# A change to a kernel

A Trainium2 kernel in raw Bass. Each change is traced through the code before it is run; then its result is given, and at the end why.

## The inputs

From the reference program:

~~~python
D_MODEL = 1024
BATCH = 1
SEQ = 256
DEPTH = 1
HEAD_DIM = 64
NSA_HEADS = 8
NSA_KV_GROUPS = 2
NSA_HPG = NSA_HEADS // NSA_KV_GROUPS
NSA_WIDTH = NSA_HEADS * HEAD_DIM
NSA_KV_WIDTH = NSA_KV_GROUPS * HEAD_DIM
CMP_LEN = 32
CMP_STRIDE = 16
CMP_HIDDEN = 2 * HEAD_DIM
SLC_BLOCK = 64
SLC_TOPN = 16
WINDOW = 512
MOBA_HEADS = 8
MOBA_WIDTH = MOBA_HEADS * HEAD_DIM
MOBA_BLOCK = 256
MOBA_TOPK = 3
TOTAL_HEADS = NSA_HEADS + MOBA_HEADS
Q_CHUNK = 32
RMS_EPS = 1e-6
COL_WIDTHS = (NSA_WIDTH, 6 * NSA_KV_WIDTH, 3 * NSA_HEADS, NSA_WIDTH, 3 * MOBA_WIDTH, MOBA_WIDTH, 2 * D_MODEL)
IN_COLS = NSA_WIDTH + 6 * NSA_KV_WIDTH + 3 * NSA_HEADS + NSA_WIDTH + 3 * MOBA_WIDTH + MOBA_WIDTH + 2 * D_MODEL
GRID_W = 64
CTX_LEN = 256
H_A = 8
KV_A = 2
G_A = H_A // KV_A
DH_A = 64
WINDOW_2 = 128
BLOCK = 128
BAND = BLOCK + 2 * WINDOW_2
H_B = 8
NOPE_B = 64
ROPE_B = 32
V_B = 64
Q_RANK = 384
KV_RANK = 256
MLA_SCALE = (NOPE_B + ROPE_B) ** -0.5
W_QA = H_A * DH_A
W_KA = KV_A * DH_A
def setup_inputs(seed=0):
    out = dict(first_inputs(seed))
    for name, value in second_inputs(seed + 1).items():
        if name != "x":
            out[name + "_2"] = value
    return out
def setup_inputs(seed=0):
    import zlib
    import numpy as np
    out = dict(_drawn_inputs(seed))
    spreads = {}
    factors = {'cmp_pe_k': 8.0,
     'ctx_2': 4.127,
     'b_mod_2': 8.0,
     'norm_attn_2': 8.0,
     'norm_ffn_2': 8.0,
     'sink_2': 8.0,
     'q_norm_2': 8.0,
     'kv_norm_2': 8.0,
     'w_q_up_2': 4.202}
    for name, (base, spread) in spreads.items():
        noise = np.random.default_rng([zlib.crc32(name.encode()), seed]).standard_normal(out[name].shape)
        drawn = base * np.exp(spread * noise) if base else spread * noise
        out[name] = __import__('jax').numpy.asarray(drawn.astype(out[name].dtype))
    for name, factor in factors.items():
        out[name] = (out[name] * factor).astype(out[name].dtype)
    return out
~~~

## The kernel

This version passes the check below. Parts that the changes do not touch are left out, as marked.

~~~python
from contextlib import ExitStack
import numpy as np
import concourse.bass as bass
from concourse import mybir
F32 = mybir.dt.float32
F32R = mybir.dt.float32r
ALU = mybir.AluOpType
ACT = mybir.ActivationFunctionType
AX_X = mybir.AxisListType.X
P = 128
S = 256
TOK = S // P
D = 1024
KC = D // P
HD = 64
EPS = 1e-6
FAR = 1e30
# ... lines 18 to 21 left out
CMPW = 16
LP = 16
CAUSAL = P + S
# ... lines 25 to 32 left out
EG = 4
NG = E // EG
STREAM = (["W0", "W1", "W2", "W3", "W4", "M0", "WC", "W5", "M1", "W6", "M2", "W7", "M3", "W8", "M4", "W9", "M5",
           "WA", "M6", "W10", "M7", "W11", "M8", "WB", "M9", "C0", "M10", "WO0", "M11", "WO1", "C1", "KU0",
           "X2", "X1", "X0", "QU", "KU1", "OUT0", "OUT1"]
          + [f"{m}{g}.{i}" for g in range(NG) for m in ("G", "U", "D") for i in range(4)])
N_DENSE = STREAM.index("G0.0")
WARM = 14
BUFFERS = 9
SECOND = STREAM.index("WA")
LATE = {"KU0": 0, "X2": 1, "X1": 0, "X0": 1, "QU": 0, "KU1": 1, "OUT0": 2, "OUT1": 3}
EXPERT_CYCLE = [0, 1, 4, 5, 6, 7, 2, 3, 8]
def buffer_of(n):
    if n >= N_DENSE:
        return EXPERT_CYCLE[(n - N_DENSE) % len(EXPERT_CYCLE)]
    return n % 2 if n < SECOND else LATE.get(STREAM[n], (1, 4, 0)[(n - SECOND) % 3])
BUFFER = [buffer_of(n) for n in range(len(STREAM))]
TURN = [BUFFER[:n + 1].count(BUFFER[n]) for n in range(len(STREAM))]
SPLIT = [n for n in STREAM if n in ("WA", "WB", "WO0", "WO1") or n != "W0" and n[0] in "WX" and n[1:].isdigit()]
WIDTH = {"W2": 280, "X2": 416}
SPLIT_AFTER = {"hT01": "X2", "modT2": "X2", "bF1": "X2", "hT10": "X2"}
DENSE = ["xT00", "xT01", "xT10", "xT11", "qa0", "qa1", "kvc", "kvs", "va0", "va1", "qb0", "qb1",
         "kb0", "cH", "kb1", "cT", "vb0", "cK", "vb1", "cS", "za0", "za1", "cP", "zb0", "zb1",
         "cO0", "cO1", "gA00", "gA10", "yaT0", "gA01", "yaT1", "gA11", "modT0", "wa00", "ybT0",
         "wa10", "ybT1", "wa01", "wa11", "gB00", "gB10", "cxT00", "cxT01", "cxT10", "cxT11",
         "gB01", "gB11", "wb00", "ck0", "wb10", "ck1", "wb01", "wb11", "mT00", "mT10", "mT01",
         "mT11", "modT1", "wo00", "cc0", "cc1", "wo10", "clT", "wo01", "wo11", "ckv00", "ckv01",
         "ckv10", "hT00", "hT01", "ckv11", "bG0", "bG1", "modT2", "bF1", "bF0", "hT10", "hT11",
# ... lines 61 to 71 stand in the diff
             "gB10": 8, "gB11": 9, "ck1": 10, "wb11": 11}
LAST_USE = {"W0": "qa1", "W1": "kvs", "W2": "va1", "W3": "qb1", "W4": "kb1", "W5": "vb1", "W6": "za1", "W7": "zb1",
            "W8": "gA10", "W9": "gA11", "W10": "gB10", "W11": "gB11", "WA": "wa11", "WB": "wb11", "WC": "cH",
            "C0": "ck1", "C1": "cc1", "KU0": "ckv11", "WO0": "wo10", "WO1": "wo11", "X2": "xa12", "X1": "xa11",
            "X0": "xa10", "QU": "qu11", "KU1": "xkv11", "OUT0": "ou10", "OUT1": "ou11"}
NSA, WIN, MOBA = range(3)
UNITS = [(NSA, j) for j in range(4)] + [(WIN, j) for j in range(4)] + [(MOBA, j) for j in range(4)]
ROUND_AFTER = {name: r for r, name in enumerate(
    ["qb0", "qb1", "kb0", "kb1", "vb0", "vb1", "za0", "za1", "zb0", "zb1", "gA00", "gA10", "gA01", "gA11"])}
def schedule():
    out = []
    for name in DENSE:
# ... lines 84 to 87 left out
        if name == "xT11":
# ... lines 89 to 118 left out
def build(nc, A, out):
    ctx = ExitStack()
    with ctx:
        def sem(name):
            return ctx.enter_context(nc.semaphore(name))
        placed = {}
        def sb(name, cols):
            start = max((a + 4 * n for a, n in placed.values()), default=SBUF_START)
            assert start + 4 * cols <= SBUF_END
# ... lines 128 to 133 left out
        x_sb = sb("x_sb", TOK * D)
# ... lines 135 to 137 left out
        rows = sb("rows", TOK * D)
# ... lines 139 to 155 left out
        def tiny(cols):
            a = used.get("small", 0)
            used["small"] = a + cols
            assert a + cols <= 1400
            return small[:, a:a + cols]
        def slot(name):
            b = BUFFER[STREAM.index(name)]
            if b < 2:
                return ring[:, b * SLOT:(b + 1) * SLOT]
            if b < 4:
                return parts[:, (b - 2) * SLOT:(b - 1) * SLOT]
            return {4: qk, 5: tabs, 6: mo, 7: vvc}[b][:, 0:SLOT]
        def slot_pieces(name):
            if BUFFER[STREAM.index(name)] < 8:
                return [slot(name)]
            return [zz, lat[:, 0:SLOT // 2]]
        def expert_weights(name, e):
            pieces = slot_pieces(name)
            n = EG // len(pieces)
            return pieces[e // n][:, e % n * 1024:e % n * 1024 + 1024]
        def arrived(eng, name):
            n = STREAM.index(name)
            eng.wait_ge(slot_in[BUFFER[n]], 16 * len(slot_pieces(name)) * TURN[n])
# ... lines 179 to 189 left out
        uT = turned[:, :].rearrange("p (c s) -> p c s", c=KC)
# ... lines 191 to 256 left out
        bias = [view(tabs, 3072, 512), view(vc, 3072, 512), view(vc, 3584, 512)]
        pick = view(lat, 0, 512, "p (j q) -> p j q", j=4)
        nfin = gG
        xs = view(tz, 0, 2048, "p (g c s) -> p g c s", g=2, c=KC)
# ... lines 261 to 268 left out
        nat = tiny(KC)
        nff = tiny(KC)
        modc = tiny(96)
        mc = modc.rearrange("p (v q) -> p v q", v=2)
# ... lines 273 to 276 left out
        wr = tiny(KC * 32).rearrange("p (c e) -> p c e", c=KC)
        fold = tiny(E)
        cc = tiny(2 * KC)
        ccE = tiny(2 * KC)
        csil = tiny(KC * 32).rearrange("p (c v) -> p c v", c=KC)
# ... lines 282 to 284 left out
        half = tiny(4)
# ... lines 286 to 295 left out
        scl = tiny(4 * KC).rearrange("p (i c) -> p i c", i=4)
# ... lines 297 to 306 left out
        bank = [ctx.enter_context(nc.psum_tensor(f"bank{i}", [P, 512], F32)) for i in range(8)]
        DB = [bank[i] for i in (0, 1, 3, 4, 5, 6, 7, 2)]
        MB = bank[2]
        SB = bank[3:5]
        TB = bank[5:7]
        VB = bank[7]
        OB = (VB, MB)
        S4 = (bank[3], bank[4], bank[0], bank[1])
# ... lines 315 to 317 left out
        slot_in = [sem(f"slot_in{i}") for i in range(BUFFERS)]
# ... lines 319 to 383 left out
        u_norm_even = sem("u_norm_even")
        u_norm = sem("u_norm")
        x2_ready = sem("x2_ready")
        logit_max = sem("logit_max")
# ... lines 388 to 393 stand in the diff
        e_tanh = sem("e_tanh")
        e_h = sem("e_h")
        e_turn = sem("e_turn")
        e_hT = sem("e_hT")
# ... lines 398 to 405 left out
        def D_(name):
            return DB[BANK_OF[name]]
        def filled(eng, name):
            eng.wait_ge(d_ready[BANK_OF[name]], USE_OF[name])
        def kept(eng, name):
            eng.wait_ge(d_free[BANK_OF[name]], USE_OF[name])
# ... lines 412 to 439 left out
        def leave(ins, name):
            ins.then_inc(d_free[BANK_OF[name]], 1)
# ... lines 442 to 473 left out
        def _(eng):
            stream = A["stream"]
            for t in range(TOK):
                eng.dma_start(xn[:, t, :], A["x"][t * P:(t + 1) * P, :]).then_inc(x_in[t], 16)
            for n, name in enumerate(STREAM):
                b = BUFFER[n]
                before = [k for k in range(n) if BUFFER[k] == b]
                if n >= N_DENSE and b == 4 and before[-1] < N_DENSE:
# ... lines 482 to 487 stand in the diff
                elif b in (2, 3):
                    filled(eng, LAST_USE[SPLIT[-1]])
                elif b == 5:
                    eng.wait_ge(u_scores, 32)
                elif b == 8:
                    filled(eng, "ou11")
                elif b >= 6:
                    eng.wait_ge(u_pv, 8)
# ... lines 496 to 502 stand in the diff
                    for h in range(2):
                        eng.dma_start(both[0][:, :, h], both[1][:, :, h]).then_inc((slot_in[b], last_in)[h], 16)
                if name == "W2":
                    eng.dma_start(tabs[:, 0:8 * CAUSAL], A["nsa_table"]).then_inc(nsa_table_in, 16)
                    eng.dma_start(tabs[:, 3072:3584], A["mod_bias"][:, 0:512]).then_inc(bias_in[0], 16)
                if name == "W9":
                    kept(eng, "cO1")
                    eng.dma_start(cn, A["ctx"].rearrange("(t p) d -> p t d", p=P)).then_inc(ctx_in, 16)
                    eng.dma_start(post, A["norm_post"].to_broadcast([P, D])).then_inc(post_in, 16)
# ... lines 512 to 519 left out
        def _(eng):
# ... lines 521 to 528 left out
            def copy(dst, src, name=None, scale=1.0):
                ins = act.activation(dst, src, ACT.Copy, scale=scale)
                if name:
                    leave(ins, name)
# ... lines 533 to 539 left out
            for t in range(TOK):
                eng.wait_ge(x_in[t], 16)
                sum_squares(xn[:, t, :], t, pt[:, 0:D])
# ... lines 543 to 546 left out
            def turned_mod(name, dst, add, mult):
                filled(eng, name)
                t = int(name[-2])
                for c in range(4):
                    k = 4 + c
                    ins = act.activation(dst[:, k, t * P:(t + 1) * P], D_(name)[:, c * P:(c + 1) * P], ACT.Identity,
                                         bias=add[:, k:k + 1], scale=mult[:, k:k + 1])
                leave(ins, name)
            def soften(u):
                eng.wait_ge(u_neg, u + 1)
                if u < 16:
                    act.activation(soft_at[u % 4], soft_at[u % 4], ACT.Exp, bias=nm2[:, u:u + 1],
# ... lines 559 to 561 left out
                    act.activation(sk2[:, u:u + 1], sink[:, h:h + 1], ACT.Exp, bias=nm2[:, u:u + 1]).then_inc(u_sink, 1)
                else:
                    eng.wait_ge(u_turn, u - 3)
                    act.activation(soft_at[u % 4], score_bank(u)[:, :], ACT.Exp, bias=nm2[:, u:u + 1], scale=MLA_SCALE,
                                   accum_out=sm2[:, u:u + 1]).then_inc(u_exp, 1)
            for kind, n in SCHEDULE:
                if kind == "split":
# ... lines 569 to 574 left out
                    copy(quarter(weight_parts, name, q), quarter(slot(name), name, q)).then_inc(split_a, 1)
                elif kind == "score":
                    u = n
                    eng.wait_ge(maxed, u + 1)
                    for b in range(2):
                        for q in range(TOK):
                            k = spn[:, u % 2, b, P * q:P + S * q]
                            ins = act.activation(k, k, ACT.Exp, bias=nm[:, u % 2, 2 * b + q:2 * b + q + 1],
# ... lines 583 to 593 left out
                elif kind == "dense":
                    name = n
                    if name in ("xT00", "xT01"):
# ... lines 597 to 600 left out
                        for c in range(4 * h, 4 * h + 4):
                            ins = act.activation(u32[:, c, 0:P], D_(name)[:, (c - 4 * h) * P:(c - 4 * h + 1) * P], ACT.Copy,
                                                 scale=gcol[:, c:c + 1])
                        leave(ins, name)
                    elif name == "xT11":
# ... lines 606 to 618 left out
                    elif name in ("va0", "va1"):
# ... lines 620 to 623 left out
                        if t == 1:
                            eng.wait_ge(const_in, 16 * (len(constants) + 1))
                            act.activation(ccE, cc, ACT.Tanh, scale=0.5).then_inc(cond_tanh, 1)
# ... lines 627 to 646 left out
                    elif name == "cT":
                        kept(eng, name)
                        act.activation(cE, cH, ACT.Tanh, scale=0.5).then_inc(c_act, 1)
# ... lines 650 to 665 left out
                    elif name in ("cxT01", "cxT11"):
                        turned_mod(name, hcT, mc[:, 1, 0:8], scl[:, 1, :])
                    elif name in ("hT01", "hT11"):
                        turned_mod(name, hfull, mc[:, 0, 0:8], scl[:, 0, :])
# ... lines 670 to 681 left out
                    elif name[:2] == "wo":
# ... lines 683 to 685 left out
                        if h == 1:
                            kept(eng, f"wo{t}0")
                            kept(eng, name)
                            sum_squares(rn[:, t, :], 4 + t, sp[:, 0:D])
                            if t == 0:
                                eng.wait_ge(x1_ready, 1)
                                sum_squares(xn[:, 0, :], 8, sp[:, 0:D])
                    elif name[:2] in ("bG", "bF"):
                        filled(eng, name)
                        h = int(name[2])
                        copy((gG if name[1] == "G" else gF)[:, 512 * h:512 * h + 512], D_(name)[:, :], name)
# ... lines 697 to 719 left out
                    elif name[:3] in ("ckv", "xkv"):
# ... lines 721 to 725 left out
                        leave(copy(vm[:, tk, 4 * h:4 * h + 4, :], src[:, :, 64:128]), name)
                        if name == "ckv11":
                            eng.wait_ge(x1_ready, 2)
                            sum_squares(xn[:, 1, :], 9, sp[:, 0:D])
# ... lines 730 to 748 left out
            def chosen(src, g):
                for c in range(4):
                    ins = act.activation(xs[:, g % 2, c, :], src[:, c * P:(c + 1) * P], ACT.Identity,
                                         bias=mc[:, 0, 24 + c:25 + c], scale=scl[:, 2, c:c + 1])
                return ins
            def soft(t):
                eng.wait_ge(logit_max, t + 1)
                leave(act.activation(aff[:, t, :], D_(f"ls{t}")[:, 0:E], ACT.Exp, bias=rst[:, t:t + 1],
                                     accum_out=rst[:, 2 + t:3 + t]), f"ls{t}")
            for name in TAIL:
                if name[:2] == "ou":
                    t, h = int(name[2]), int(name[3])
                    if name == "ou11":
                        soft(0)
                    eng.wait_ge(x2_ready, 2 * t + h + 1)
                    sum_squares(xn[:, t, 512 * h:512 * h + 512], 14 + t if h else t, sp[:, 0:512])
                elif name in ("rT01", "rT11"):
                    turned_mod(name, uT, mc[:, 0, 24:32], scl[:, 2, :])
                    if name == "rT11":
# ... lines 768 to 776 stand in the diff
                    eng.wait_ge(e_h, g)
                act.activation(hE, bank[0][:, :], ACT.Tanh, scale=0.5).then_inc(e_tanh, 1)
                if g == 0:
                    eng.wait_ge(side_turn, 1)
                    copy(ohT[:, 0:2, :], bank[2][:, :].rearrange("p (g s) -> p g s", g=2)).then_inc(side_a, 1)
                if g < NG - 1:
                    eng.wait_ge(side_turn, g + 2)
                    chosen(bank[2], g + 1).then_inc(side_a, 1)
                eng.wait_ge(e_turn, g + 1)
                copy(hT, bank[0][:, :], scale=0.5).then_inc(e_hT, 1)
            for n, (h, t) in enumerate((h, t) for h in range(2) for t in range(TOK)):
                eng.wait_ge(e_out, NG + n)
                sum_squares(bank[4 + 2 * t + h][:, :], 4 * h + t, sp[:, 0:512])
        @block.gpsimd
        def _(eng):
            pool = nc.gpsimd
            pool.memset(half[:, 2:3], -0.5)
# ... lines 794 to 800 left out
            for n, (k, w) in enumerate([(0, 1), (1, 1), (2, 2), (6, 2), (4, 1), (8, 1), (5, 1), (9, 1), (10, 2), (12, 2),
# ... lines 802 to 808 left out
                pool.tensor_tensor(rs[:, k:k + w], ss[:, k:k + w], half[:, 2:3].to_broadcast([P, w]), ALU.pow)\
                    .then_inc(roots, 1)
                if n == 1:
                    eng.wait_ge(blocks_ready, 2)
                    pool.memset(view(vc, 512, 512), 0.0).then_inc(zeroed, 1)
                    both = [t_.rearrange("p (a b) -> p a b", a=4) for t_ in (tabs[:, 0:8 * CAUSAL], A["moba_table"])]
                    for i in range(2):
                        eng.wait_ge(masked, 6 + 2 * i)
                        eng.dma_start(both[0][:, i::2], both[1][:, i::2]).then_inc(moba_table_in[i], 16)
# ... lines 818 to 825 left out
        def _(eng):
            pe_ = nc.tensor
            def begin(name):
                if USE_OF[name] >= 2:
                    eng.wait_ge(d_free[BANK_OF[name]], USE_OF[name] - 1)
                return D_(name)
            def turn(dst, src, n=P, m=P):
                return pe_.transpose(dst, src, ident[0:n, 0:n])
            def turn_tiles(name, src, cols=P):
                o = begin(name)
                for c in range(4):
                    ins = turn(o[:, c * P:(c + 1) * P], src[:, c * P:(c + 1) * P])
                ins.then_inc(d_ready[BANK_OF[name]], 1)
            def product(o, lhs, rhs, chunks):
                for c in range(chunks):
                    ins = pe_.matmul(o, lhs(c), rhs(c), start=(c == 0), stop=(c == chunks - 1))
                return ins
            def parts_product(name, outs_, lhs, rhs, chunks, quarter=0, last=False):
                k = SPLIT.index(name)
                for i, o in enumerate(outs_):
                    for c in range(chunks):
                        if not last and i == 0 and c % 2 == 0:
                            eng.wait_ge(split_v, 4 * k + quarter + c // 2 + 1)
                        for n, (a, b) in enumerate(((0, 0), (0, 1), (1, 0))):
                            ins = pe_.matmul(o, lhs(a, c, i), rhs(b, c, i), start=(c == 0 and n == 0),
                                             stop=(c == chunks - 1 and n == 2))
                        if last and i == len(outs_) - 1 and c % 2 == 1 and c < chunks - 1:
                            ins.then_inc(part_used, 1)
                return ins
            split_weights = [weight_parts[:, a * SLOT:a * SLOT + SLOT].rearrange("p (c n) -> p c n", c=KC) for a in range(2)]
            def turned_products(name, sl, col, last):
                w, u = split_weights, (uhigh, xlow)
                return parts_product(sl, [D_(name)[:, 0:S], D_(name)[:, S:2 * S]],
                                     lambda a, c, i: w[a][:, c, col + P * i:col + P * i + P], lambda b, c, i: u[b][:, c, :],
                                     KC, 0, last)
            def split_rows(name, sl, t, low, last, width=512):
                w, u = split_weights, (uhigh, low)
                return parts_product(sl, [D_(name)[:, 0:width]], lambda a, c, i: u[a][:, c, t * P:(t + 1) * P],
                                     lambda b, c, i: w[b][:, c, 0:width], KC, 0, last)
            def rows_product(name, w, col, width, t, src, dst=0, chunks=KC):
                return product(D_(name)[:, dst:dst + width], lambda c: src[:, c, t * P:(t + 1) * P],
                               lambda c: w[:, c, col:col + width], chunks)
            def weights(name, chunks, width):
                return slot(name)[:, 0:chunks * width].rearrange("p (c n) -> p c n", c=chunks)
            def done(ins, name):
                ins.then_inc(d_ready[BANK_OF[name]], 1)
            def first_queries(name, col):
                w = weights("W0", KC, 512)
                for i in range(2):
                    for c in range(KC):
# ... lines 876 to 878 left out
                        ins = pe_.matmul(D_(name)[:, S * i:S * i + S], w[:, c, col + P * i:col + P * i + P], u32[:, c, :],
                                         start=(c == 0), stop=(c == KC - 1))
# ... lines 881 to 884 left out
            def dense(name):
# ... lines 886 to 892 left out
                elif name in ("qa0", "qa1", "qb0", "qb1", "kb0", "kb1"):
                    i = int(name[2])
                    begin(name)
# ... lines 896 to 1214 left out
            def logits(t):
# ... lines 1216 to 1218 left out
                begin(name)
                for c in range(KC):
# ... lines 1221 to 1223 left out
                done(ins, name)
            def logit_sums(t):
                name = f"ls{t}"
                kept(eng, f"lg{t}")
                begin(name)
                done(pe_.matmul(D_(name)[:, 0:E], partial[:, t, :], fold, start=True, stop=True), name)
            def tail(name):
                if name[:3] == "ou1":
                    t, h = int(name[2]), int(name[3])
                    begin(name)
                    w = weights(f"OUT{h}", KC, 512)
                    for c in range(KC):
                        if name == "ou11" and c == 4:
                            logits(0)
                        if name == "ou11" and c == 6:
                            logit_sums(0)
                        ins = pe_.matmul(D_(name)[:, :], oT[:, c, t * P:(t + 1) * P], w[:, c, :], start=(c == 0),
                                         stop=(c == KC - 1))
                    done(ins, name)
                elif name[:2] == "rT":
                    t, h = int(name[2]), int(name[3])
                    eng.wait_ge(normed, 7 + 2 * t + h)
                    turn_tiles(name, rn[:, t, 512 * h:512 * h + 512])
                elif name == "lg1":
                    logits(1)
                elif name == "ls1":
                    logit_sums(1)
                elif name == "afT":
                    eng.wait_ge(aff_ready, 2)
                    begin(name)
                    for t in range(TOK):
                        ins = turn(D_(name)[0:E, t * P:(t + 1) * P], aff[:, t, :])
                    done(ins, name)
                    unread(WARM)
                elif name == "slT":
                    eng.wait_ge(slots_ready, 1)
                    begin(name)
# ... lines 1261 to 1273 stand in the diff
                return ins
            def first_output(h, first, last):
                name = f"ou0{h}"
                if first == 0:
                    arrived(eng, f"OUT{h}")
                    eng.wait_ge(u_exp, 30)
                    begin(name)
                w = weights(f"OUT{h}", KC, 512)
                for c in range(first, last):
                    eng.wait_ge(u_out, c + 1)
                    ins = pe_.matmul(D_(name)[:, :], oT[:, c, 0:P], w[:, c, :], start=(c == 0), stop=(c == KC - 1))
                if last == KC:
                    done(ins, name)
# ... lines 1287 to 1298 left out
                    first_output(0, 0, 4)
                unit_turn(2 * s - 2)
                unit_turn(2 * s - 1)
            first_output(0, 4, 6)
            pair_pv(7, range(4))
# ... lines 1304 to 1320 stand in the diff
                            c = 2 * i + k
# ... lines 1322 to 1327 stand in the diff
                    eng.wait_ge(e_y2, g)
                if g == 0:
                    eng.wait_ge(oh_ready, 3)
                    for i in range(2):
                        for k in range(2):
                            for t in range(TOK):
                                a = (2 * i + k) * P
                                ins = turn(bank[2 + i][:, k * S + t * P:k * S + (t + 1) * P], ohv[:, t, a:a + P])
                    ins.then_inc(side_turn, 1)
                    eng.wait_ge(side_a, 1)
                    eng.wait_ge(side_v, 1)
# ... lines 1339 to 1345 stand in the diff
                    ins = turn(bank[0][:, i * P:(i + 1) * P], hA[:, i * P:(i + 1) * P])
                ins.then_inc(e_turn, 1)
                eng.wait_ge(e_hT, g + 1)
                if g < NG - 1:
                    eng.wait_ge(side_a, g + 2)
# ... lines 1351 to 1356 stand in the diff
                            eng.wait_ge(last_in, 16)
                        for e in range(EG):
                            ins = pe_.matmul(bank[2 + h][32 * e:32 * e + 32, :], hT[:, i * P + 32 * e:i * P + 32 * e + 32],
                                             w[e][:, 512 * h:512 * h + 512], start=(i == 0), stop=(i == 3),
# ... lines 1361 to 1364 left out
                if g == 0:
                    eng.wait_ge(x2_ready, 2 * TOK)
                    for h in range(2):
                        for t in range(TOK):
                            pe_.matmul(bank[4 + 2 * t + h][:, :], ident[:, :], xn[:, t, 512 * h:512 * h + 512],
                                       start=True, stop=False)
                for h in range(2):
                    eng.wait_ge((e_y, e_y2)[h], g + 1)
                    for t in range(TOK):
                        ins = pe_.matmul(bank[4 + 2 * t + h][:, :], ohT[:, g, t * P:(t + 1) * P],
# ... lines 1375 to 1378 left out
        def _(eng):
# ... lines 1380 to 1386 left out
            def mean_root(k, w, width, n_squares):
                eng.wait_ge(squares, n_squares)
                dve.tensor_scalar(ss[:, k:k + w], ss[:, k:k + w], 1.0 / width, EPS, ALU.mult, ALU.add).then_inc(means, 1)
                n_mean[0] += 1
                eng.wait_ge(roots, n_mean[0])
            def first_half(k, n_squares):
                eng.wait_ge(squares, n_squares)
                own(dve.tensor_scalar(ss[:, k:k + 1], ss[:, k:k + 1], 1.0 / D, EPS, ALU.mult, ALU.add))
            def half_root(k, k_first, n_squares):
                eng.wait_ge(squares, n_squares)
                dve.scalar_tensor_tensor(ss[:, k:k + 1], ss[:, k:k + 1], 1.0 / D, ss[:, k_first:k_first + 1],
                                         ALU.mult, ALU.add).then_inc(means, 1)
                n_mean[0] += 1
                eng.wait_ge(roots, n_mean[0])
            def turned_mod(name, dst, add, mult):
                filled(eng, name)
                t, h = int(name[-2]), int(name[-1])
                for c in range(4):
                    k = 4 * h + c
                    o, i = dst[:, k, t * P:(t + 1) * P], D_(name)[:, c * P:(c + 1) * P]
                    if add is None:
                        ins = dve.tensor_scalar(o, i, mult[:, k:k + 1], None, ALU.mult)
                    else:
                        ins = dve.tensor_scalar(o, i, mult[:, k:k + 1], add[:, k:k + 1], ALU.mult, ALU.add)
                leave(ins, name)
            def normalise(t, k, n_squares, dst=rn):
                mean_root(k + t, 1, D, n_squares)
                dve.tensor_scalar(dst[:, t, :], xn[:, t, :], rs[:, k + t:k + t + 1], None, ALU.mult).then_inc(normed, 1)
            def block1_norm(t):
                mean_root(4 + t, 1, D, 5 + 2 * t)
                eng.wait_ge(post_in, 16)
                own(dve.scalar_tensor_tensor(rn[:, t, :], rn[:, t, :], rs[:, 4 + t:5 + t], post, ALU.mult, ALU.mult))
                dve.tensor_tensor(xn[:, t, :], xn[:, t, :], rn[:, t, :], ALU.add).then_inc(x1_ready, 1)
                eng.wait_ge(x1_ready, t + 1)
            def rotate(x, t, heads, n, at):
# ... lines 1422 to 1433 left out
                return dve.tensor_tensor(x, a, b, ALU.add)
# ... lines 1435 to 1438 left out
            def late_x(t):
# ... lines 1440 to 1446 left out
                dve.tensor_scalar(ss[:, i:i + 1], ss[:, i:i + 1], 1.0 / QR, EPS, ALU.mult, ALU.add)
                dve.tensor_scalar(ss[:, i + 1:i + 2], ss[:, i + 1:i + 2], 1.0 / KVR, EPS, ALU.mult, ALU.add)\
# ... lines 1449 to 1532 left out
            def unit_sum(u):
                eng.wait_ge(u_exp, u + 1)
                if u < 16:
                    eng.wait_ge(u_sink, u + 1)
                    dve.tensor_tensor(sm2[:, u:u + 1], sm2[:, u:u + 1], sk2[:, u:u + 1], ALU.add).then_inc(u_summed, 1)
# ... lines 1538 to 1545 left out
            for kind, n in SCHEDULE:
# ... lines 1547 to 1569 left out
                elif kind == "mod":
                    if n % 4 == 3:
                        eng.wait_ge(mod_used, n + 1)
                        eng.wait_ge(bias_in[min(n // 4, 1)], 16)
                        dve.tensor_tensor(mod[:, n // 4, :], MB[:, :], bias[n // 4], ALU.add).then_inc(mod_kept, 1)
# ... lines 1575 to 1590 left out
                elif kind == "dense":
# ... lines 1592 to 1705 left out
                    elif name[:2] == "wb":
# ... lines 1707 to 1713 left out
                        dve.tensor_tensor(m, m, e, ALU.add).then_inc(m_ready, 1)
# ... lines 1715 to 1748 left out
                    elif name[:2] == "hT":
                        t, h = int(name[2]), int(name[3])
                        c, q = slice(4 * h, 4 * h + 4), slice(t * P, (t + 1) * P)
                        if h == 0:
                            turned_mod(name, hfull, mc[:, 0, 0:8], scl[:, 0, :])
# ... lines 1754 to 1766 left out
                    elif name == "kwT":
                        filled(eng, name)
                        leave(dve.tensor_copy(kwin, D_(name)[:, :]), name)
                        dve.tensor_copy(xv.rearrange("p (t d) -> p t d", t=TOK), px[:, :, VA:VA + P])
                    elif name[:2] in ("lq", "lk"):
# ... lines 1772 to 1774 left out
                        leave(dve.tensor_tensor(dst[:, :, t * P:(t + 1) * P],
# ... lines 1776 to 1781 left out
                    elif name[:2] in ("qm", "kx", "kc") and int(name[2]) % 2 == 1:
                        filled(eng, name)
                        leave(dve.tensor_copy(mla_turned(name), D_(name)[0:QK, :].rearrange("p (h s) -> p h s", h=2)),
# ... lines 1785 to 1795 left out
            def chosen(src, g):
                for i in range(4):
                    c = 4 + i
                    ins = dve.tensor_scalar(xs[:, g % 2, c, :], src[:, i * P:(i + 1) * P], scl[:, 2, c:c + 1],
                                            mc[:, 0, 24 + c:25 + c], ALU.mult, ALU.add)
                return ins
            def partial_logits(t):
                filled(eng, f"lg{t}")
                leave(dve.tensor_copy(partial[:, t, :], D_(f"lg{t}")[:, 0:P]), f"lg{t}")
# ... lines 1805 to 1811 left out
            own(dve.tensor_tensor(fold, ident[:, 0:E], ident[:, 32:32 + E], ALU.add))
            for i in range(2, 4):
                own(dve.tensor_tensor(fold, fold, ident[:, 32 * i:32 * i + E], ALU.add))
            for name in TAIL:
                if name == "ou11":
                    partial_logits(0)
                    softened(0)
                if name[:2] == "ou":
# ... lines 1820 to 1825 left out
                    leave(dve.tensor_tensor(r, D_(name)[:, :], gG[:, 512 * h:512 * h + 512], ALU.mult), name)
                    kept(eng, name)
                    dve.tensor_tensor(x, x, r, ALU.add).then_inc(x2_ready, 1)
# ... lines 1829 to 1834 left out
                elif name in ("rT00", "rT10"):
                    turned_mod(name, uT, mc[:, 0, 24:32], scl[:, 2, :])
                elif name == "lg1":
                    partial_logits(1)
                elif name == "ls1":
                    softened(1)
                elif name == "afT":
                    dve.memset(zer[0:E], 0.0)
                    filled(eng, name)
                    leave(dve.tensor_copy(affT[0:E], D_(name)[0:E, 0:S]), name)
# ... lines 1845 to 1852 left out
                    own(dve.tensor_tensor_scan(cum[0:E], msk[0:E], zer[0:E], 0.0, ALU.add, ALU.add))
                    dve.tensor_tensor(cum[0:E], cum[0:E], msk[0:E], ALU.mult).then_inc(slots_ready, 1)
                elif name == "slT":
                    filled(eng, name)
                    leave(dve.tensor_copy(slt, D_(name)[:, 0:2 * E].rearrange("p (t e) -> p t e", t=TOK)), name)
                    kept(eng, name)
                    for lo, n_ in ((0, EG), (EG, E - EG)):
                        for t in range(TOK):
# ... lines 1861 to 1869 stand in the diff
                                                oh[:, t, :].rearrange("p (e s) -> p e s", e=E), bc(aff[:, t, :], CAP), ALU.mult)
                    ins.then_inc(oh_ready, 1)
            for g in range(NG):
                eng.wait_ge(e_tanh, g + 1)
                own(dve.scalar_tensor_tensor(hA, hE, 1.0, bank[0][:, :], ALU.add, ALU.mult))
                experts_done(eng, "U", g)
                dve.tensor_tensor(hA, hA, bank[1][:, :], ALU.mult).then_inc(e_h, 1)
                if g == 0:
                    eng.wait_ge(side_turn, 1)
                    dve.tensor_copy(ohT[:, 2:4, :], bank[3][:, :].rearrange("p (g s) -> p g s", g=2)).then_inc(side_v, 1)
                if g < NG - 1:
                    eng.wait_ge(side_turn, g + 2)
                    chosen(bank[3], g + 1).then_inc(side_v, 1)
# ... lines 1883 to 1885 left out
                dve.tensor_tensor(yE[:, 0:512], bank[2][:, :], gF[:, 0:512], ALU.mult).then_inc(e_y, 1)
                experts_done(eng, "D", g)
                dve.tensor_tensor(yE[:, 512:1024], bank[3][:, :], gF[:, 512:1024], ALU.mult).then_inc(e_y2, 1)
            def final_mean(t):
                eng.wait_ge(squares, 19 + t)
                dve.scalar_tensor_tensor(ss[:, 4 + t:5 + t], ss[:, 4 + t:5 + t], 1.0 / D, ss[:, t:t + 1],
                                         ALU.mult, ALU.add).then_inc(means, 1)
            def final_rows(t, h):
                cols = slice(512 * h, 512 * h + 512)
                dve.scalar_tensor_tensor(xn[:, t, cols], bank[4 + 2 * t + h][:, :], rs[:, 4 + t:5 + t], nfin[:, cols],
# ... lines 1896 to 1907 left out
def shape_tables():
# ... lines 1909 to 1921 left out
    bias = np.full((P, 2, 4, 2, CMPW), -FAR, np.float32)
    mask = np.zeros((P, 2, 4, 2, CMPW), np.float32)
    for t in range(2):
        for j in range(4):
            for g in range(2):
                d = cd[t * P:(t + 1) * P]
                bias[:, t, j, g, :N_CMP] = np.where(d >= 0, -np.float32(slopes[0::2][4 * g + j]) * d, -FAR)
# ... lines 1929 to 1941 left out
    return {
        "ident": np.eye(P, dtype=np.float32), "nsa_table": table(slopes[0::2]), "moba_table": table(slopes[1::2]),
        "cmp_bias": bias.reshape(P, -1), "cmp_mask": mask.reshape(P, -1), "window_mask": win.reshape(P, -1),
        "rope": rope, "iota": np.tile(np.arange(1, CAP + 1, dtype=np.float32), (P, 1)),
    }
def chunks(w):
    return w.reshape(-1, P, w.shape[1]).transpose(1, 0, 2)
def stream_of(a):
# ... lines 1950 to 1964 left out
    out_rows = np.concatenate([pair, np.arange(512, D)])
# ... lines 1966 to 1968 left out
    flat = {n: chunks(p).reshape(P, -1) for n, p in parts.items()}
    for n, width in WIDTH.items():
        flat[n] = np.pad(chunks(parts[n]), ((0, 0), (0, 0), (0, 512 - width))).reshape(P, -1)
    for n in ("WA", "WB"):
        flat[n] = chunks(parts[n]).reshape(P, 4, 2, 512).transpose(0, 2, 1, 3).reshape(P, -1)
    flat["WC"] = np.concatenate([chunks(a[f"cmp_w1_{k}"][0].reshape(-1, P)).reshape(P, -1) for k in "kv"], 1)
    wm = chunks(a["w_mod_2"][0])
    for n in range(12):
        flat[f"M{n}"] = wm[:, 2 * (n % 4):2 * (n % 4) + 2, 2048 * (n // 4):2048 * (n // 4) + 2048].reshape(P, -1)
    out = np.zeros((len(STREAM), P, SLOT), np.float32)
    for g in range(NG):
        for m, src in (("G", "w_gate_2"), ("U", "w_up_2"), ("D", "w_down_2")):
            e = a[src][0][EG * g:EG * g + EG]
            e = e.reshape(EG, -1, P, e.shape[2]).transpose(2, 0, 1, 3)
            for i in range(4):
                flat[f"{m}{g}.{i}"] = (e[:, :, 2 * i:2 * i + 2] if m != "D" else e[:, :, i]).reshape(P, -1)
    for n, name in enumerate(STREAM):
# ... lines 1986 to 2017 left out
~~~

## The check

Each version is built for the chip and then run in the instruction-level simulator with its race detector on. The run must end, and the outputs must be finite and agree with the reference within bounds. A version can fail by a data race, a semaphore race, a deadlock, NaN or inf, wrong values, a read of memory that it has not written, or a refusal by the build. The simulator fills memory that was never written with NaN and refuses most reads of bytes that still belong to an earlier tile.

## Change 1, to the kernel above

~~~diff
--- before.py
+++ after.py
@@ -61,11 +61,13 @@
          "kc0", "kc1", "kc3", "xa02", "kc2", "xa12", "xa01", "xa11", "xa00", "lq0", "lq1",
          "xa10", "lk0", "lk1", "qu00", "qu01", "xkv00", "xkv01", "qwT0", "qu10", "qwT1", "kwT",
          "qu11", "xkv10", "xkv11", "qm0", "qm1", "qm2", "qm3", "kx0", "kx1", "kx2", "kx3"]
-TAIL = ["ou00", "ou01", "ou10", "rT00", "rT01", "ou11", "rT10", "rT11", "lg1", "ls1", "afT", "slT", "gx0", "gx1"]
-ROUTER = {"xT10": 2, "xT11": 3, "rT00": 2, "rT01": 3, "rT10": 4, "rT11": 5, "lg0": 6, "ls0": 7, "lg1": 6, "ls1": 7}
+TAIL = ["ou00", "ou01", "ou10", "rT00", "rT01", "ou11", "rT10", "rT11", "lg1", "ls1", "afT", "slT", "gx0", "gx1", "gx2", "gx3",
+        "gx4", "gx5", "gx6", "gx7"]
+ROUTER = {"xT10": 2, "xT11": 3, "rT00": 2, "rT01": 3, "rT10": 4, "rT11": 5, "lg0": 6, "ls0": 7, "lg1": 6, "ls1": 7,
+          **{f"gx{c}": 2 + c % 4 for c in range(KC)}}
 GROUPS = [name for name in DENSE + TAIL if name not in ROUTER]
 BANK_OF = {name: n % 2 for n, name in enumerate(GROUPS)} | ROUTER
-assert BANK_OF["gx0"] == 0 and BANK_OF["gx1"] == 1
+REUSED = STREAM[N_DENSE + len(EXPERT_CYCLE)]
 ORDER = DENSE + ["lg0", "ls0"] + TAIL
 USE_OF = {name: sum(BANK_OF[m] == BANK_OF[name] for m in ORDER[:n + 1]) for n, name in enumerate(ORDER)}
 MOD_AFTER = {"qb1": 0, "cT": 1, "za0": 2, "za1": 3, "cO1": 4, "gA11": 5, "wa10": 6, "wa11": 7,
@@ -388,6 +390,8 @@
         aff_ready = sem("aff_ready")
         slots_ready = sem("slots_ready")
         oh_ready = sem("oh_ready")
+        half_used = sem("half_used")
+        half_in = sem("half_in")
         side_turn = sem("side_turn")
         side_a = sem("side_a")
         side_v = sem("side_v")
@@ -482,6 +486,10 @@
                     filled(eng, "kx2")
                     filled(eng, "kx3")
                 elif before:
+                    if name == REUSED:
+                        eng.wait_ge(half_used, 1)
+                        both = [t_.rearrange("p (e h n) -> p e h n", e=EG, h=2) for t_ in (slot(name), stream[n, :, :])]
+                        eng.dma_start(both[0][:, :, 0], both[1][:, :, 0]).then_inc(half_in, 16)
                     released(eng, STREAM[before[-1]])
                 elif b == 4:
                     eng.wait_ge(scores, len(UNITS))
@@ -496,7 +504,9 @@
                 pieces = slot_pieces(name)
                 for i, piece in enumerate(pieces):
                     w = SLOT // len(pieces)
-                    if name != STREAM[-1]:
+                    if name == REUSED:
+                        eng.dma_start(both[0][:, :, 1], both[1][:, :, 1]).then_inc(slot_in[b], 16)
+                    elif name != STREAM[-1]:
                         eng.dma_start(piece, stream[n, :, i * w:(i + 1) * w]).then_inc(slot_in[b], 16)
                 if name == STREAM[-1]:
                     both = [t_.rearrange("p (e h n) -> p e h n", e=EG, h=2) for t_ in (slot(name), stream[n, :, :])]
@@ -768,9 +778,11 @@
                         eng.dma_start(nfin, A["norm_final"].to_broadcast([P, D])).then_inc(fin_in, 16)
                 elif name == "ls1":
                     soft(1)
-                elif name == "gx0":
+                elif name[:2] == "gx" and int(name[2]) % 2:
                     filled(eng, name)
-                    leave(chosen(D_(name), 0), name)
+                    c = int(name[2])
+                    leave(act.activation(xs[:, 0, c, :], D_(name)[:, 0:P], ACT.Identity,
+                                         bias=mc[:, 0, 24 + c:25 + c], scale=scl[:, 2, c:c + 1]), name)
             for g in range(NG):
                 experts_done(eng, "G", g)
                 if g:
@@ -1261,13 +1273,13 @@
                     for t in range(TOK):
                         ins = turn(D_(name)[:, t * E:(t + 1) * E], cum[0:E, t * P:(t + 1) * P], E)
                     done(ins, name)
-                elif name in ("gx0", "gx1"):
-                    eng.wait_ge(oh_ready, 1)
-                    begin(name)
-                    done(gather(D_(name), 0, int(name[2])), name)
-            def gather(o, g, half):
-                for i in range(4):
-                    c = 4 * half + i
+                elif name[:2] == "gx":
+                    if name == "gx0":
+                        eng.wait_ge(oh_ready, 1)
+                    begin(name)
+                    done(gather(D_(name), 0, [int(name[2])]), name)
+            def gather(o, g, chunks):
+                for i, c in enumerate(chunks):
                     for t in range(TOK):
                         ins = pe_.matmul(o[:, i * P:(i + 1) * P], rn[:, t, c * P:(c + 1) * P], oh[:, t, g * P:(g + 1) * P],
                                          start=(t == 0), stop=(t == TOK - 1))
@@ -1304,17 +1316,21 @@
             first_output(1, 0, 6)
             first_output(0, 6, KC)
             first_output(1, 6, KC)
-            for name in TAIL:
+            for name in TAIL[:-4]:
                 tail(name)
             for g in range(NG):
                 for m, b in (("G", 0), ("U", 1)):
-                    if g == 0 and m == "G":
-                        kept(eng, "gx0")
+                    if g == 0:
+                        kept(eng, ("afT", "slT")[b])
                     if g:
                         eng.wait_ge(e_hT if b == 0 else e_h, g)
                     for i in range(4):
-                        if (g, m, i) == (0, "G", 2):
-                            kept(eng, "gx1")
+                        if (g, m) == (0, "G"):
+                            if i in (1, 2):
+                                tail(f"gx{2 * i + 2}")
+                                tail(f"gx{2 * i + 3}")
+                            kept(eng, f"gx{2 * i}")
+                            kept(eng, f"gx{2 * i + 1}")
                         arrived(eng, f"{m}{g}.{i}")
                         w = [expert_weights(f"{m}{g}.{i}", e).rearrange("p (k n) -> p k n", k=2) for e in range(EG)]
                         for k in range(2):
@@ -1322,6 +1338,8 @@
                             for e in range(EG):
                                 ins = pe_.matmul(bank[b][32 * e:32 * e + 32, :], xs[:, g % 2, c, e * CAP:(e + 1) * CAP], w[e][:, k, :],
                                                  start=(c == 0), stop=(c == KC - 1), tile_position=(0, 32 * e))
+                            if (g, m, c) == (0, "G", 0):
+                                ins.then_inc(half_used, 1)
                         ins.then_inc(e_used, 1)
                 if g:
                     eng.wait_ge(e_y, g)
@@ -1339,7 +1357,7 @@
                 if g < NG - 1:
                     eng.wait_ge(oh_ready, 2)
                     for i in range(2):
-                        ins = gather(bank[2 + i], g + 1, i)
+                        ins = gather(bank[2 + i], g + 1, range(4 * i, 4 * i + 4))
                     ins.then_inc(side_turn, 1)
                 eng.wait_ge(e_h, g + 1)
                 for i in range(4):
@@ -1351,6 +1369,8 @@
                     eng.wait_ge(side_v, g + 2)
                 for i in range(4):
                     arrived(eng, f"D{g}.{i}")
+                    if f"D{g}.{i}" == REUSED:
+                        eng.wait_ge(half_in, 16)
                     w = [expert_weights(f"D{g}.{i}", e) for e in range(EG)]
                     for h in range(2):
                         if h == 1 and f"D{g}.{i}" == STREAM[-1]:
@@ -1861,9 +1881,12 @@
                             ins = dve.tensor_tensor(oh[:, t, lo * CAP:(lo + n_) * CAP].rearrange("p (e s) -> p e s", e=n_),
                                                     bc(slt[:, t, lo:lo + n_], CAP), over(iota, n_), ALU.is_equal)
                         ins.then_inc(oh_ready, 1)
-                elif name == "gx1":
+                elif name[:2] == "gx" and int(name[2]) % 2 == 0:
                     filled(eng, name)
-                    leave(chosen(D_(name), 0), name)
+                    c = int(name[2])
+                    leave(dve.tensor_scalar(xs[:, 0, c, :], D_(name)[:, 0:P], scl[:, 2, c:c + 1], mc[:, 0, 24 + c:25 + c],
+                                            ALU.mult, ALU.add), name)
+                elif name == "gx7":
                     eng.wait_ge(oh_ready, 2)
                     for t in range(TOK):
                         ins = dve.tensor_tensor(ohv[:, t, :].rearrange("p (e s) -> p e s", e=E),
~~~

### Trace

1. Inventory, in the diff's order.
 - TAIL grows from gx0, gx1 to gx0..gx7. ROUTER places gx{c} in DB index 2 + c%4, so they leave GROUPS. REUSED is defined.
 - Two semaphores are added: half_used and half_in.
 - The stream queue sends an early half copy of REUSED, then the other half to slot_in.
 - ACT handles odd gx, one 128-column chunk each.
 - PE runs one gather per chunk, and gather takes a chunk list.
 - PE's tail loop stops four names early. gx4..gx7 are interleaved into the G products of g=0, with new kept waits.
 - half_used is incremented after chunk 0, the side gather uses a range, and D products wait on half_in.
 - DVE handles even gx, and the ohv build moves to gx7.

2. Bank assignment. DB = bank (0,1,3,4,5,6,7,2). Index 2..5 gives banks 3, 4, 5, 6: gx0/gx4 in bank 3, gx1/gx5 in 4, gx2/gx6 in 5, gx3/gx7 in 6. The removed names stood last in GROUPS, so every other name keeps its parity. The old assertion gave gx0 bank 0 and gx1 bank 1, hence afT is in bank 0 and slT in bank 1.

3. Counts. For DB 2 the order is xT10, rT00, gx0, gx4, so uses are 1, 2, 3, 4. begin(gx0) waits d_free[2] >= 2 and begin(gx4) waits >= 3. For DB 4 it is rT10, gx2, gx6: 1, 2, 3. DB 3 has xT11, rT01, gx1, gx5, and DB 5 has rT11, gx3, gx7. Each name is left exactly once: rT00/rT10 and the even gx by DVE, rT01/rT11 and the odd gx by ACT. No wait can be met by a different reader's increment, because PE never begins use n+1 before n is freed.

4. PE order. TAIL has 20 names, so `TAIL[:-4]` ends at gx3. In G0:
 - i=0: kept gx0, gx1; chunks 0, 1.
 - i=1: tail gx4, gx5; kept gx2, gx3; chunks 2, 3.
 - i=2: tail gx6, gx7; kept gx4, gx5; chunks 4, 5.
 - i=3: kept gx6, gx7; chunks 6, 7.
With `c = 2 * i + k`, every chunk's xs write has been waited for before its read. Could an engine be stuck? DVE goes gx0, 2, 4, 6 and ACT 1, 3, 5, 7, each waiting only for its filled. gx4's begin needs gx0 freed, already waited for at i=0. No cycle appears.

5. Accumulation. The G group in bank 0 is open from i=0 to i=3 while gx4..gx7 start groups in banks 3 to 6. The Trainium skill's PSUM page limits a first matmul's clearing to its own bank, so bank 0's sums survive. Each gx pair t=0,1 has start at t=0, writing columns 0:128, and the readers take `D_(name)[:, 0:P]`.

6. Bank reuse afterwards. G0 writes bank 0 after kept afT, and U0 writes bank 1 after kept slT, whose readers are the DVE copies. Side turns write banks 2 and 3. Bank 3's last reader is gx4 on DVE, kept at i=2. The residual matmuls write banks 4 to 7. The readers of gx5, gx6, gx7 are kept by i=3, and bank 7 holds none of the new groups. So no PE write can meet an ACT or DVE read there. The body of unread(WARM) is left out; it is on PE, and its target cannot be checked.

7. Operand values. The former ACT chosen used `mc[:, 0, 24 + c:25 + c]` and `scl[:, 2, c:c + 1]`; both new branches use the same pair for c. ACT gets Identity with bias and scale, and DVE mult then add with scl first: the same formula. Shapes are [128,128], output SBUF and one PSUM input, legal on both engines.

8. Does ACT now touching chunks 5, 7 and DVE chunks 0, 2 of xs create an unordered overlap with older data in tz? ACT writes chunk 5 only after filled gx5. PE issues that after kept gx0, which DVE signals after finishing both oh builds. ACT's chunks 1, 3 were ACT's before. DVE's chunk 0 follows filled gx0, which follows slT and afT, hence ACT's soft(1) through aff_ready. The next writers of xs[0] come at g=1 after side_turn 3, behind all G0 reads on PE. This closes as far as the printed aliases show.

9. The ohv build. It now follows gx6 on DVE and increments oh_ready to 3. PE waits for 3 only after U0, and DVE needs nothing from that point, so there is no deadlock. PE's g+1 gather waits oh_ready 2, already satisfied. Where ohv lies is left out. It was already concurrent with the tail of G0 before, since gx1 was freed before it ran.

10. REUSED. The expert order is G0.0..3, U0.0..3, D0.0, D0.1, and index 9 is D0.1, buffer 0, whose predecessor is G0.0. `elif before` is reached, since b is 0. The early DMA writes columns e*1024 + 0..511. G0.0 is viewed as `(k n)` with k=2, so those columns are exactly k=0, chunk 0. half_used goes on the e=3 matmul of c=0. The skill's TensorE page says matmuls complete in program order, so e=0..2 have finished their reads too. The k=1 half, columns 512..1023, is written only after released(G0.0).

11. Arrival. arrived(D0.1) waits for slot_in[0] at 16*TURN. One piece contributes one 16, from the second half DMA. The first half has its own half_in, 16 in all, and PE waits `half_in, 16` before D0.1's matmuls. Separate semaphores avoid the shared-count trap that the DMA page describes. The next user of buffer 0 waits released(D0.1), after both halves were waited for. D0.1 is not STREAM[-1], so the last_in path is unaffected, and `both` is rebuilt there.

12. Could the stream queue stall on half_used? Entries ahead of D0.1 include G0.1..D0.0. D0.0 needs ou11, produced before G0. PE's c=0 needs G0.0, afT, gx0 and gx1 only. The new wait is weaker than the release that follows it. No cycle.

13. Increments on one instruction: half_used sits on k=0 and e_used on k=1 of i=0, so they are distinct, and e_used still counts once per slice. `gather` still ends in return ins, and ranges 0..3 and 4..7 rebuild the old halves. KC, STREAM and EXPERT_CYCLE are defined before use.

14. Weighing. No fault was found. The riskiest new access is the early overwrite of G0.0's first half. It is closed by `if (g, m, c) == (0, "G", 0): ins.then_inc(half_used, 1)` with the matching (e h n) split, and by `eng.wait_ge(half_in, 16)` on the reading side. The remaining doubt is hidden aliases of ohv and the target of unread. The forecast is a pass.

Verdict before the run: it passes the check (chance of passing: 88 in 100).

### Result

The version passed the check.

## Why change 1 passed

A near version failed with a data race:

~~~text
PsumBankConflict: PSUM bank conflict (core 0): Activation READ(bank3) and the earlier DVE READ(bank3) both use PSUM bank 3, partitions 0-31, and nothing orders them: the earlier instruction is DVE instruction #664 and engine Activation is only synchronized with DVE instructions through #661.
[cut]
~~~

From that version to this one (the hunks that bear on the fault; 2 others are left out):

~~~diff
--- before.py
+++ after.py
@@ -62,7 +62,8 @@
          "xa10", "lk0", "lk1", "qu00", "qu01", "xkv00", "xkv01", "qwT0", "qu10", "qwT1", "kwT",
          "qu11", "xkv10", "xkv11", "qm0", "qm1", "qm2", "qm3", "kx0", "kx1", "kx2", "kx3"]
-TAIL = ["ou00", "ou01", "ou10", "rT00", "rT01", "ou11", "rT10", "rT11", "lg1", "ls1", "afT", "slT", "gx0", "gx1", "gx2", "gx3"]
+TAIL = ["ou00", "ou01", "ou10", "rT00", "rT01", "ou11", "rT10", "rT11", "lg1", "ls1", "afT", "slT", "gx0", "gx1", "gx2", "gx3",
+        "gx4", "gx5", "gx6", "gx7"]
 ROUTER = {"xT10": 2, "xT11": 3, "rT00": 2, "rT01": 3, "rT10": 4, "rT11": 5, "lg0": 6, "ls0": 7, "lg1": 6, "ls1": 7,
-          "gx0": 2, "gx1": 3, "gx2": 4, "gx3": 5}
+          **{f"gx{c}": 2 + c % 4 for c in range(KC)}}
 GROUPS = [name for name in DENSE + TAIL if name not in ROUTER]
 BANK_OF = {name: n % 2 for n, name in enumerate(GROUPS)} | ROUTER
@@ -780,9 +779,9 @@
                 elif name == "ls1":
                     soft(1)
-                elif name[:2] == "gx":
+                elif name[:2] == "gx" and int(name[2]) % 2:
                     filled(eng, name)
-                    c = 2 * int(name[2]) + 1
-                    act.activation(xs[:, 0, c, :], D_(name)[:, P:2 * P], ACT.Identity,
-                                   bias=mc[:, 0, 24 + c:25 + c], scale=scl[:, 2, c:c + 1]).then_inc(first_a, 1)
+                    c = int(name[2])
+                    leave(act.activation(xs[:, 0, c, :], D_(name)[:, 0:P], ACT.Identity,
+                                         bias=mc[:, 0, 24 + c:25 + c], scale=scl[:, 2, c:c + 1]), name)
             for g in range(NG):
                 experts_done(eng, "G", g)
@@ -1279,5 +1278,5 @@
                         eng.wait_ge(oh_ready, 1)
                     begin(name)
-                    done(gather(D_(name), 0, range(2 * int(name[2]), 2 * int(name[2]) + 2)), name)
+                    done(gather(D_(name), 0, [int(name[2])]), name)
             def gather(o, g, chunks):
                 for i, c in enumerate(chunks):
@@ -1329,7 +1328,8 @@
                         if (g, m) == (0, "G"):
                             if i in (1, 2):
-                                tail(f"gx{i + 1}")
-                            eng.wait_ge(first_v, i + 1)
-                            eng.wait_ge(first_a, i + 1)
+                                tail(f"gx{2 * i + 2}")
+                                tail(f"gx{2 * i + 3}")
+                            kept(eng, f"gx{2 * i}")
+                            kept(eng, f"gx{2 * i + 1}")
                         arrived(eng, f"{m}{g}.{i}")
                         w = [expert_weights(f"{m}{g}.{i}", e).rearrange("p (k n) -> p k n", k=2) for e in range(EG)]
@@ -1882,10 +1882,10 @@
                                                     bc(slt[:, t, lo:lo + n_], CAP), over(iota, n_), ALU.is_equal)
                         ins.then_inc(oh_ready, 1)
-                elif name[:2] == "gx":
+                elif name[:2] == "gx" and int(name[2]) % 2 == 0:
                     filled(eng, name)
-                    c = 2 * int(name[2])
-                    dve.tensor_scalar(xs[:, 0, c, :], D_(name)[:, 0:P], scl[:, 2, c:c + 1], mc[:, 0, 24 + c:25 + c],
-                                      ALU.mult, ALU.add).then_inc(first_v, 1)
-                if name == "gx3":
+                    c = int(name[2])
+                    leave(dve.tensor_scalar(xs[:, 0, c, :], D_(name)[:, 0:P], scl[:, 2, c:c + 1], mc[:, 0, 24 + c:25 + c],
+                                            ALU.mult, ALU.add), name)
+                elif name == "gx7":
                     eng.wait_ge(oh_ready, 2)
                     for t in range(TOK):
~~~

The easiest place to break was one PSUM bank drained by two engines. Each `gx` gather now fills one chunk, `done(gather(D_(name), 0, [int(name[2])]), name)`, and the parity tests give each name a single reader. `2 + c % 4` keeps that parity. Banks 3 and 5 (gx0/gx4, gx2/gx6) are read by DVE, and banks 4 and 6 (gx1/gx5, gx3/gx7) by ACT. The earlier `rT` readers follow the same split.

The near version gathered two chunks per bank. ACT read `D_(name)[:, P:2 * P]` and DVE read `D_(name)[:, 0:P]` after the same `filled`, signalling `first_a` and `first_v` to PE only. The message reports two reads of bank 3, Activation and DVE, with nothing that orders them. The pair is likely gx0's two drains, since gx0 was the only gx name in bank 3.

The rule comes from the message, and the Trainium skill's PSUM page agrees: ScalarE and VectorE may not access one bank and quadrant together, read against read and disjoint columns included. There a collision ends with status 1004 and mostly wrong data for the readers. A chip run of the near version is not run.

The kernel before the change was protected by whole-bank `chosen` drains: gx0 in bank 0 by ACT, gx1 in bank 1 by DVE.

The trace in hindsight. The forecast was right. Steps 2 to 4 hold the deciding facts: the bank map, the use counts, and DVE on even names with ACT on odd. They never state that ACT and DVE must not read one bank together. Step 6 tests only PE writes against readers, and step 14 ranks the early weight overwrite as riskiest, so the near version's hazard was closed by listed facts and not by a stated check.

Step 6 left the target of `unread` open, step 8 relied on unprinted `aff_ready` increments and printed aliases only, step 9 left the place of `ohv` open, and steps 10 and 11 used the unprinted body of `released`. The pass settles these for the checker's run only.

To carry over. When a change splits the draining of a PSUM result between ScalarE and VectorE, check for each bank that only one of them reads it at a time, or that a wait orders the two, even for reads of disjoint columns.
